# A change to a kernel

A Trainium2 kernel in Tile. Each change is traced through the code before it is run; then its result is given, and at the end why.

## The inputs

From the reference program:

~~~python
D_MODEL = 1024
BATCH = 1
SEQ = 1024
DEPTH = 2
EXPAND = 2
D_INNER = EXPAND * D_MODEL
N_HEADS = 8
HEAD_QK = D_MODEL // N_HEADS
HEAD_V = D_INNER // N_HEADS
QK_W = N_HEADS * HEAD_QK
CONV_K = 4
CHUNK = 64
NORM_EPS = 1e-6
N_MIXERS = 2
N_GDN = (DEPTH + 1) // 2
N_MLSTM = DEPTH // 2
GDN_IN = 2 * QK_W + 2 * D_INNER + 2 * N_HEADS
MLSTM_IN = 2 * QK_W + 3 * D_INNER + 2 * N_HEADS
kernel_name = 'hybrid_gdn_mlstm_interleaved'
_drawn_inputs = setup_inputs
def setup_inputs(seed: int = 0) -> dict:
    key = jax.random.key(seed)
    ks = jax.random.split(key, 16)
    nrm = jax.random.normal
    x = nrm(ks[0], (BATCH, SEQ, D_MODEL), jnp.float32)
    norm_w = 1.0 + 0.02 * nrm(ks[1], (DEPTH, D_MODEL), jnp.float32)
    final_norm_w = 1.0 + 0.02 * nrm(ks[2], (D_MODEL,), jnp.float32)
    gdn_w_in = nrm(ks[3], (N_GDN, D_MODEL, GDN_IN), jnp.float32) * D_MODEL ** -0.5
    gdn_conv_w = nrm(ks[4], (N_GDN, CONV_K, 2 * QK_W + D_INNER), jnp.float32) * CONV_K ** -0.5
    gdn_a_log = jnp.log(jax.random.uniform(ks[5], (N_GDN, N_HEADS), jnp.float32, 1.0, 16.0))
    dt = jnp.exp(jax.random.uniform(ks[6], (N_GDN, N_HEADS), jnp.float32, jnp.log(1e-3), jnp.log(1e-1)))
    gdn_dt_bias = dt + jnp.log(-jnp.expm1(-dt))
    gdn_norm_w = 1.0 + 0.02 * nrm(ks[7], (N_GDN, HEAD_V), jnp.float32)
    gdn_w_out = nrm(ks[8], (N_GDN, D_INNER, D_MODEL), jnp.float32) * D_INNER ** -0.5
    mlstm_w_in = nrm(ks[9], (N_MLSTM, D_MODEL, MLSTM_IN), jnp.float32) * D_MODEL ** -0.5
    mlstm_conv_w = nrm(ks[10], (N_MLSTM, CONV_K, 2 * QK_W), jnp.float32) * CONV_K ** -0.5
    mlstm_i_bias = 0.1 * nrm(ks[11], (N_MLSTM, N_HEADS), jnp.float32)
    mlstm_f_bias = jnp.linspace(3.0, 6.0, N_HEADS, dtype=jnp.float32)[None, :] + 0.1 * nrm(ks[12], (N_MLSTM, N_HEADS), jnp.float32)
    mlstm_norm_w = 1.0 + 0.02 * nrm(ks[13], (N_MLSTM, HEAD_V), jnp.float32)
    mlstm_w_out = nrm(ks[14], (N_MLSTM, D_INNER, D_MODEL), jnp.float32) * D_INNER ** -0.5
    return {'x': x, 'norm_w': norm_w, 'final_norm_w': final_norm_w,
            'gdn_w_in': gdn_w_in, 'gdn_conv_w': gdn_conv_w, 'gdn_a_log': gdn_a_log, 'gdn_dt_bias': gdn_dt_bias,
            'gdn_norm_w': gdn_norm_w, 'gdn_w_out': gdn_w_out,
            'mlstm_w_in': mlstm_w_in, 'mlstm_conv_w': mlstm_conv_w, 'mlstm_i_bias': mlstm_i_bias,
            'mlstm_f_bias': mlstm_f_bias, 'mlstm_norm_w': mlstm_norm_w, 'mlstm_w_out': mlstm_w_out}
def setup_inputs(seed=0):
    import zlib
    import numpy as np
    out = dict(_drawn_inputs(seed))
    spreads = {}
    factors = {'final_norm_w': 7.719, 'gdn_norm_w': 5.015, 'mlstm_i_bias': 64.0, 'mlstm_norm_w': 33.368}
    for name, (base, spread) in spreads.items():
        noise = np.random.default_rng([zlib.crc32(name.encode()), seed]).standard_normal(out[name].shape)
        drawn = base * np.exp(spread * noise) if base else spread * noise
        out[name] = __import__('jax').numpy.asarray(drawn.astype(out[name].dtype))
    for name, factor in factors.items():
        out[name] = (out[name] * factor).astype(out[name].dtype)
    return out
~~~

## The kernel

This version passes the check below.

~~~python
from contextlib import ExitStack
import concourse.bass as bass
import concourse.tile as tile
from concourse import mybir
from concourse.masks import make_identity
from concourse._compat import with_exitstack
F32 = mybir.dt.float32
F32R = mybir.dt.float32r
BF16 = mybir.dt.bfloat16
AF = mybir.ActivationFunctionType
ALU = mybir.AluOpType
AX = mybir.AxisListType
PSUM = bass.MemoryType.PSUM
P = 128
T = 1024
D = 1024
NT = T // P
KT = D // P
H = 8
DK = 128
DV = 256
ET = DV // P
QK = H * DK
DI = H * DV
EPS = 1e-6
NEG = -1e30
BLK = 32
NB = P // BLK
DIAG = BLK * P + BLK
HT = 4
TH = HT * P
@with_exitstack
def hybrid_kernel(ctx, tc, x_in, norm_w, final_norm_w, gdn_w_in, gdn_conv_w, gdn_a_log, gdn_dt_bias, gdn_norm_w,
                  gdn_w_out, mlstm_w_in, mlstm_conv_w, mlstm_i_bias, mlstm_f_bias, mlstm_norm_w, mlstm_w_out, out):
    nc = tc.nc
    mm = nc.tensor.matmul
    V, A, G = nc.vector, nc.scalar, nc.gpsimd
    const = ctx.enter_context(tc.tile_pool(name="const", bufs=1))
    big = ctx.enter_context(tc.tile_pool(name="big", bufs=1))
    wp = ctx.enter_context(tc.tile_pool(name="wp", bufs=2))
    hp = ctx.enter_context(tc.tile_pool(name="hp", bufs=2))
    sp = ctx.enter_context(tc.tile_pool(name="sp", bufs=2))
    dp = ctx.enter_context(tc.tile_pool(name="dp", bufs=1, space=bass.MemoryType.DRAM))
    pw = ctx.enter_context(tc.tile_pool(name="pw", bufs=8, space=PSUM))
    banks = {"p": 2, "b": 2, "c": 2, "d": 2}
    def pwork(name, tag="b"):
        return pw.tile([P, 512], F32, tag=tag, bufs=banks[tag], name=name)
    x = [big.tile([P, D], F32, name=f"x{c}") for c in range(NT)]
    for c in range(NT):
        nc.sync.dma_start(x[c], x_in[0, c * P:(c + 1) * P, :])
        if c == 0:
            nw0 = wp.tile([P, D], F32, tag="wraw", bufs=2, name="nw0")
            nc.sync.dma_start(nw0, norm_w[0].partition_broadcast(P))
    ident = const.tile([P, P], F32, name="ident")
    make_identity(nc, ident)
    ones = const.tile([P, P], F32, name="ones")
    G.memset(ones, 1.0)
    tri = sp.tile([P, P], F32, tag="sqr", bufs=1, name="tri")
    G.affine_select(tri, ones, pattern=[[1, P]], compare_op=ALU.is_ge, fill=0.0, base=0, channel_multiplier=-1)
    tail = sp.tile([P, P], F32, tag="xs", bufs=1, name="tail")
    G.affine_select(tail, ones, pattern=[[-1, P]], compare_op=ALU.is_gt, fill=0.0, base=0, channel_multiplier=1)
    cmask = const.tile([P, P], F32, name="cmask")
    G.memset(cmask, 0.0)
    G.affine_select(cmask, cmask, pattern=[[1, P]], compare_op=ALU.is_ge, fill=NEG, base=0, channel_multiplier=-1)
    def block_mask(name, blocks):
        m = const.tile([P, P], F32, name=name)
        G.memset(m, 0.0)
        for j0, j1, i0, i1 in blocks:
            G.memset(m[:, i0:i1], 1.0)
            for base, step in ((-j0, 1), (j1 - 1, -1)):
                G.affine_select(m[:, i0:i1], m[:, i0:i1], pattern=[[0, i1 - i0]], compare_op=ALU.is_ge, fill=0.0,
                                base=base, channel_multiplier=step)
        return m
    dmask = block_mask("dmask", [(b, b + BLK, b, b + BLK) for b in range(0, P, BLK)])
    lmask = {s: block_mask(f"lmask{s}", [(b, b + s, b + s, b + 2 * s) for b in range(0, P, 2 * s)]) for s in (32, 64)}
    mhalf = const.tile([P, 8], F32, name="mhalf")
    G.memset(mhalf, -0.5)
    phalf = const.tile([P, 8], F32, name="phalf")
    G.memset(phalf, 0.5)
    junk = const.tile([P, 512], BF16, name="junk")
    def columns(src_rows, n, name):
        rows = sp.tile([n, P], F32, tag="w", name=f"{name}_rows")
        nc.scalar.dma_start(rows, src_rows)
        ps = pwork(f"{name}_ps")
        nc.tensor.transpose(ps[:, :n], rows, ident[:n, :n])
        cols = const.tile([P, n], F32, name=name)
        V.tensor_copy(cols, ps[:, :n])
        return cols
    gcw = columns(gdn_conv_w[0].rearrange("t (c p) -> (t c) p", p=P), 4 * 32, "gcw")
    mcw = columns(mlstm_conv_w[0].rearrange("t (c p) -> (t c) p", p=P), 4 * 16, "mcw")
    gnw = columns(gdn_norm_w[0].rearrange("(e p) -> e p", p=P), ET, "gnw")
    mnw = columns(mlstm_norm_w[0].rearrange("(e p) -> e p", p=P), ET, "mnw")
    alog = const.tile([P, H], F32, name="alog")
    nc.scalar.dma_start(alog, gdn_a_log[0].partition_broadcast(P))
    dtb = const.tile([P, H], F32, name="dtb")
    nc.scalar.dma_start(dtb, gdn_dt_bias[0].partition_broadcast(P))
    ibias = const.tile([P, H], F32, name="ibias")
    nc.scalar.dma_start(ibias, mlstm_i_bias[0].partition_broadcast(P))
    fbias = const.tile([P, H], F32, name="fbias")
    nc.scalar.dma_start(fbias, mlstm_f_bias[0].partition_broadcast(P))
    h_hi = big.tile([P, KT, T], F32R, name="h_hi")
    h_lo = big.tile([P, KT, T], F32R, name="h_lo")
    def rstd_of(c, name):
        s2 = sp.tile([P, 2], F32, tag="s2", bufs=4, name=f"{name}_s2")
        ss = sp.tile([P, 1], F32, tag="ss", bufs=8, name=f"{name}_ss")
        for i in range(2):
            A.activation(junk, x[c][:, i * 512:(i + 1) * 512], AF.Square, accum_out=s2[:, i:i + 1])
        V.tensor_tensor(ss, s2[:, 0:1], s2[:, 1:2], ALU.add)
        V.tensor_scalar(ss, ss, 1.0 / D, EPS, ALU.mult, ALU.add)
        G.tensor_tensor(ss, ss, mhalf[:, :1], ALU.pow)
        return ss
    def load_row(src, name):
        t = wp.tile([P, D], F32, tag="wraw", bufs=2, name=name)
        nc.sync.dma_start(t, src.partition_broadcast(P))
        return t
    def prenorm(layer, nw):
        for c in range(NT):
            rstd = rstd_of(c, f"n{layer}_{c}")
            dst = slice(c * P, (c + 1) * P)
            for i in range(2):
                ps = pwork(f"hT{layer}_{c}_{i}", "p").rearrange("p (k t) -> p k t", k=4)
                hn = hp.tile([P, 512], F32, tag="acc", bufs=3, name=f"hn{layer}_{c}_{i}")
                s = slice(i * 512, (i + 1) * 512)
                V.scalar_tensor_tensor(hn, x[c][:, s], rstd, nw[:, s], ALU.mult, ALU.mult)
                for k in range(4):
                    nc.tensor.transpose(ps[:, k, :], hn[:, k * P:(k + 1) * P], ident)
                ks = slice(i * 4, i * 4 + 4)
                A.copy(h_hi[:, ks, dst], ps)
                V.tensor_tensor(h_lo[:, ks, dst], ps, h_hi.bitcast(F32)[:, ks, dst], ALU.subtract)
    def load_w(src, shape, name):
        raw = wp.tile(shape, F32, tag="wraw", bufs=2, name=f"{name}_raw")
        nc.sync.dma_start(raw, src)
        return raw
    def split(raw, name):
        shape = list(raw.shape)
        hi = wp.tile(shape, F32R, tag="ws_hi", bufs=3, name=f"{name}_hi")
        lo = wp.tile(shape, F32R, tag="ws_lo", bufs=3, name=f"{name}_lo")
        A.copy(hi, raw)
        V.tensor_tensor(lo, raw, hi.bitcast(F32), ALU.subtract)
        return hi, lo
    def proj_t(w, c0, n, name):
        shape = [P, KT, n]
        raw = load_w(w[:, c0:c0 + n].rearrange("(k p) n -> p k n", p=P), shape, name)
        parts = [split(raw[:, kh * 4:kh * 4 + 4, :], f"{name}_{kh}") for kh in range(2)]
        res = []
        for half in range(2):
            ps = pwork(f"{name}_ps{half}", "p")
            ts = slice(half * TH, (half + 1) * TH)
            for k in range(KT):
                hi, lo = parts[k // 4]
                for i, (w_, h_) in enumerate(((hi, h_hi), (hi, h_lo), (lo, h_hi))):
                    mm(ps[:n, :], w_[:, k % 4, :], h_[:, k, ts], start=k == 0 and i == 0, stop=k == KT - 1 and i == 2)
            res.append(ps)
        return res
    def conv_silu(pss, cw, ntile, tl, dsts, name):
        col = lambda tap: cw[:, tap * ntile + tl:tap * ntile + tl + 1]
        last = None
        for half, (ps, dst) in enumerate(zip(pss, dsts)):
            A.activation(dst, ps, AF.Copy, scale=col(3))
            if half == 0:
                last = sp.tile([P, 3], F32, tag="last", bufs=3, name=f"{name}_last")
                V.tensor_copy(last, ps[:, TH - 3:])
            for d in (1, 2, 3):
                V.scalar_tensor_tensor(dst[:, d:], ps[:, :TH - d], col(3 - d), dst[:, d:], ALU.mult, ALU.add)
                if half:
                    V.scalar_tensor_tensor(dst[:, :d], last[:, 3 - d:], col(3 - d), dst[:, :d], ALU.mult, ALU.add)
            A.activation(dst, dst, AF.Silu)
    def conv_qk(w, cw, ntile, h, st, name):
        for nm, c0, tl in (("k", QK + h * DK, H + h), ("q", h * DK, h)):
            ps = proj_t(w, c0, P, f"{name}{nm}{h}")
            st[nm] = [hp.tile([P, TH], F32, tag=nm, bufs=3, name=f"{name}{nm}T{h}_{half}") for half in range(2)]
            conv_silu(ps, cw, ntile, tl, st[nm], f"{name}{nm}{h}")
    def load_wout(w, h, nw, name):
        res = []
        for e in range(ET):
            r0 = h * DV + e * P
            raw = load_w(w[r0:r0 + P, :], [P, D], f"{name}_{e}")
            hi = wp.tile([P, D], F32R, tag=f"wo_hi{e}", bufs=1, name=f"{name}_hi{e}")
            lo = wp.tile([P, D], F32R, tag=f"wo_lo{e}", bufs=1, name=f"{name}_lo{e}")
            A.activation(hi, raw, AF.Copy, scale=nw[:, e:e + 1])
            V.scalar_tensor_tensor(lo, raw, nw[:, e:e + 1], hi.bitcast(F32), ALU.mult, ALU.subtract)
            res.append((hi, lo))
        return res
    def gate_and_out(o_ps, r, gate, wo, c, name):
        g = sp.tile([P, DV], F32, tag="g", name=f"{name}_g")
        A.activation(g, o_ps[:, :DV], AF.Copy, scale=r)
        gp = pwork(f"{name}_gp", "d")
        for e in range(ET):
            nc.tensor.transpose(gp[:, e * P:(e + 1) * P], g[:, e * P:(e + 1) * P], ident)
        g3 = g.rearrange("p (e t) -> p e t", e=ET)
        V.tensor_tensor(g3, gp[:, :DV].rearrange("p (e t) -> p e t", e=ET), gate[:, :, c * P:(c + 1) * P], ALU.mult)
        ghi = sp.tile([P, ET, P], F32R, tag="ghi", name=f"{name}_ghi")
        glo = sp.tile([P, ET, P], F32R, tag="glo", name=f"{name}_glo")
        A.copy(ghi, g3)
        V.tensor_tensor(glo, g3, ghi.bitcast(F32), ALU.subtract)
        for s in range(0, D, 512):
            ps = pwork(f"{name}_out{s}", "d")
            n = 0
            for e in range(ET):
                hi, lo = wo[e]
                for a, b in ((ghi, hi), (ghi, lo), (glo, hi)):
                    mm(ps, a[:, e, :], b[:, s:s + 512], start=n == 0, stop=n == 3 * ET - 1)
                    n += 1
            V.tensor_tensor(x[c][:, s:s + 512], x[c][:, s:s + 512], ps, ALU.add)
    def rms_factor(o_ps, extra, name):
        r = sp.tile([P, 1], F32, tag="r", bufs=4, name=f"{name}_r")
        A.activation(junk[:, :DV], o_ps[:, :DV], AF.Square, accum_out=r)
        V.scalar_tensor_tensor(r, r, 1.0 / DV, extra, ALU.mult, ALU.add)
        G.tensor_tensor(r, r, mhalf[:, :1], ALU.pow)
        return r
    def log1p_exp_neg_abs(t, name):
        mk = lambda s: sp.tile([P, H * NT], F32, tag=f"lp_{s}", bufs=1, name=f"{name}_{s}")
        z, s, s2, p = mk("z"), mk("s"), mk("s2"), mk("p")
        V.scalar_tensor_tensor(z, t, -1.0, t, ALU.mult, ALU.max)
        A.activation(z, z, AF.Exp, scale=-1.0)
        V.tensor_scalar(s, z, 2.0, None, ALU.add)
        V.reciprocal(s, s)
        V.tensor_tensor(s, s, z, ALU.mult)
        V.tensor_tensor(s2, s, s, ALU.mult)
        V.tensor_scalar(p, s2, 1.0 / 17, None, ALU.mult)
        for n in (15, 13, 11, 9, 7, 5, 3):
            V.scalar_tensor_tensor(p, p, 1.0 / n, s2, ALU.add, ALU.mult)
        V.scalar_tensor_tensor(p, p, 1.0, s, ALU.add, ALU.mult)
        V.tensor_scalar(p, p, 2.0, None, ALU.mult)
        return p
    hc = lambda t: t.rearrange("p (h c) -> p h c", c=NT)
    prenorm(0, nw0)
    GA = 2 * QK + 2 * DI
    def gate_columns(w, c0, name):
        n = 2 * H
        raw = load_w(w[:, c0:c0 + n].rearrange("(k p) n -> p k n", p=P), [P, KT, n], name)
        wg = sp.tile([P, KT, 2 * n], F32R, tag="wg", bufs=1, name=f"{name}_w")
        A.copy(wg[:, :, :n], raw)
        V.tensor_tensor(wg[:, :, n:], raw, wg.bitcast(F32)[:, :, :n], ALU.subtract)
        gt_ps = pwork(f"{name}_t")
        for half in range(2):
            ps = pwork(f"{name}_ps{half}", "p")
            for k in range(KT):
                for i, h_ in enumerate((h_hi, h_lo)):
                    mm(ps[:2 * n, :], wg[:, k, :], h_[:, k, half * TH:(half + 1) * TH], start=k == 0 and i == 0,
                       stop=k == KT - 1 and i == 1)
            row = hp.tile([2 * n, TH], F32, tag="acc", bufs=3, name=f"{name}_row{half}")
            A.copy(row, ps[:2 * n, :])
            for c in range(HT):
                c_ = (half * HT + c) * 2 * n
                nc.tensor.transpose(gt_ps[:, c_:c_ + 2 * n], row[:, c * P:(c + 1) * P], ident[:2 * n, :2 * n])
        parts = gt_ps[:, :NT * 2 * n].rearrange("p (c n) -> p n c", c=NT)
        res = sp.tile([P, n, NT], F32, tag="gcols", bufs=1, name=f"{name}_c")
        V.tensor_copy(res, parts[:, :n, :])
        V.tensor_tensor(res, res, parts[:, n:, :], ALU.add)
        return res
    NG = H * NT
    gt = gate_columns(gdn_w_in[0], GA, "ggate")
    gk = lambda name: const.tile([P, H * NT], F32, name=name)
    a_t, beta = gk("a_t"), gk("beta")
    V.tensor_tensor(hc(a_t), gt[:, :H, :], dtb.unsqueeze(2).to_broadcast([P, H, NT]), ALU.add)
    A.activation(hc(beta), gt[:, H:, :], AF.Exp, scale=-1.0)
    V.tensor_scalar(beta, beta, 1.0, None, ALU.add)
    V.reciprocal(beta, beta)
    lp = log1p_exp_neg_abs(a_t, "sp")
    V.scalar_tensor_tensor(a_t, a_t, 0.0, lp, ALU.max, ALU.add)
    A.activation(alog, alog, AF.Exp)
    V.scalar_tensor_tensor(hc(a_t), hc(a_t), -1.0, alog.unsqueeze(2).to_broadcast([P, H, NT]), ALU.mult, ALU.mult)
    gcs, nlam, ekd, dec = gk("gcs"), gk("nlam"), gk("ekd"), gk("dec")
    cum = pwork("cum")
    mm(cum[:, :NG], tri, a_t, start=True, stop=True)
    mm(cum[:, NG:2 * NG], tail, a_t, start=True, stop=True)
    mm(cum[:, 2 * NG:3 * NG], ones, a_t, start=True, stop=True)
    V.tensor_copy(gcs, cum[:, :NG])
    A.activation(nlam, cum[:, :NG], AF.Exp)
    V.tensor_scalar(nlam, nlam, -1.0, None, ALU.mult)
    A.activation(ekd, cum[:, NG:2 * NG], AF.Exp)
    A.activation(dec, cum[:, 2 * NG:3 * NG], AF.Exp)
    gr_ps = pwork("gr_ps")
    nc.tensor.transpose(gr_ps[:NG, :P], gcs, ident)
    gr_sb = sp.tile([NG, P], F32, tag="rr", bufs=1, name="gr_sb")
    V.tensor_copy(gr_sb, gr_ps[:NG, :P])
    g_dram = dp.tile([H, T], F32, name="g_dram")
    nc.sync.dma_start(g_dram.rearrange("h (c t) -> (h c) t", t=P), gr_sb)
    def to_tokens(t, v, e, name):
        vp = pwork(name)
        for c in range(HT):
            nc.tensor.transpose(vp[:, c * P:(c + 1) * P], t[:, c * P:(c + 1) * P], ident)
        A.copy(v[:, :, e * P:(e + 1) * P], vp.rearrange("p (c d) -> p c d", c=HT))
    def gdn_v(h, st):
        st["v"] = [hp.tile([P, HT, DV], F32, tag="v", bufs=2, name=f"gv{h}_h{half}") for half in range(2)]
        for e in range(ET):
            ps = proj_t(gdn_w_in[0], 2 * QK + h * DV + e * P, P, f"gv{h}_{e}")
            t = [hp.tile([P, TH], F32, tag="acc", bufs=3, name=f"gvT{h}_{e}_{half}") for half in range(2)]
            conv_silu(ps, gcw, 32, 2 * H + 2 * h + e, t, f"gv{h}_{e}")
            for half in range(2):
                to_tokens(t[half], st["v"][half], e, f"gvp{h}_{e}_{half}")
        for half, v in enumerate(st["v"]):
            V.tensor_tensor(v, v, st["irk"][:, half * HT:half * HT + HT].unsqueeze(2).to_broadcast([P, HT, DV]),
                            ALU.mult)
    def gdn_z(h, st):
        st["gate"] = hp.tile([P, ET, T], F32, tag="gate", bufs=1, name=f"gz{h}")
        for e in range(ET):
            ps = proj_t(gdn_w_in[0], 2 * QK + DI + h * DV + e * P, P, f"gzp{h}_{e}")
            for half in range(2):
                A.activation(st["gate"][:, e, half * TH:(half + 1) * TH], ps[half], AF.Silu)
    def gdn_prepare(h, st):
        sk = sp.tile([P, NT], F32, tag="sk", name=f"sk{h}")
        sq = sp.tile([P, NT], F32, tag="sq", name=f"sq{h}")
        b = sp.tile([P, NT], F32, tag="b", name=f"b{h}")
        irk = sp.tile([P, NT], F32, tag="irk", name=f"irk{h}")
        eq = sp.tile([P, NT], F32, tag="eq", name=f"eq{h}")
        nb = sp.tile([P, NT], F32, tag="nb", name=f"nb{h}")
        st.update(b=b, eq=eq, irk=irk, kd=[], at=[], nt=[], tt=[])
        nd = sp.tile([NB * NT, BLK, BLK], F32, tag="nd", bufs=1, name=f"nd{h}")
        for half in range(2):
            q, k = st["q"][half], st["k"][half]
            g0 = h * NT + half * HT
            hs, gs = slice(half * HT, half * HT + HT), slice(g0, g0 + HT)
            for nm, t, s in (("k", k, sk), ("q", q, sq)):
                tp = pwork(f"tp{nm}{h}_{half}")
                for c in range(HT):
                    nc.tensor.transpose(tp[:, c * P:(c + 1) * P], t[:, c * P:(c + 1) * P], ident)
                junk = sp.tile([P, TH], F32, tag="sqr", bufs=1, name=f"sqr{nm}{h}_{half}")
                A.activation(junk, tp, AF.Square)
                V.tensor_reduce(s[:, hs], junk.rearrange("p (c d) -> p c d", c=HT), AX.X, ALU.add)
                if nm == "k":
                    kd = hp.tile([P, HT, P], F32, tag="kd", bufs=2, name=f"kd{h}_{half}")
                    V.tensor_tensor(kd, tp.rearrange("p (c d) -> p c d", c=HT),
                                    ekd[:, gs].unsqueeze(2).to_broadcast([P, HT, P]), ALU.mult)
                    st["kd"].append(kd)
            V.tensor_scalar(sk[:, hs], sk[:, hs], EPS, None, ALU.add)
            V.reciprocal(b[:, hs], sk[:, hs])
            V.tensor_tensor(b[:, hs], b[:, hs], beta[:, gs], ALU.mult)
            V.tensor_scalar(nb[:, hs], b[:, hs], -1.0, None, ALU.mult)
            G.tensor_tensor(irk[:, hs], sk[:, hs], phalf[:, :HT], ALU.pow)
            V.tensor_scalar(eq[:, hs], sq[:, hs], 1e-6, EPS * DK, ALU.add, ALU.mult)
            grow_b = hp.tile([P, TH], F32, tag="rowb", bufs=1, name=f"growb{h}_{half}")
            nc.sync.dma_start(grow_b, g_dram[h, half * TH:(half + 1) * TH].partition_broadcast(P))
            at = hp.tile([P, HT, P], F32, tag="at", bufs=3, name=f"at{h}_{half}")
            nt = hp.tile([P, HT, P], F32, tag="nt", bufs=2, name=f"nt{h}_{half}")
            for c in range(HT):
                V.scalar_tensor_tensor(at[:, c, :], grow_b[:, c * P:(c + 1) * P], gcs[:, g0 + c:g0 + c + 1],
                                       cmask, ALU.subtract, ALU.min)
            A.activation(at, at, AF.Exp)
            for c2 in range(0, HT, 2):
                gq = pwork(f"gq{h}_{half}_{c2}").rearrange("p (c n i) -> p c n i", c=2, n=2)
                for c in range(2):
                    s_ = slice((c2 + c) * P, (c2 + c + 1) * P)
                    mm(gq[:, c, 0, :], k[:, s_], k[:, s_], start=True, stop=True)
                    mm(gq[:, c, 1, :], k[:, s_], q[:, s_], start=True, stop=True)
                for c in range(2):
                    cc = c2 + c
                    V.scalar_tensor_tensor(nt[:, cc, :], gq[:, c, 0, :], nb[:, half * HT + cc:half * HT + cc + 1],
                                           at[:, cc, :], ALU.mult, ALU.mult)
                V.tensor_tensor(at[:, c2:c2 + 2, :], gq[:, :, 1, :], at[:, c2:c2 + 2, :], ALU.mult)
            st["at"].append(at)
            st["nt"].append(nt)
            nt_dram = dp.tile([HT, NB * DIAG], F32, tag="nt", bufs=2, name=f"nt_dram{h}_{half}")
            nc.sync.dma_start(nt_dram[:, :P * P].rearrange("c (p i) -> p c i", i=P), nt)
            diag = nt_dram.rearrange("c (b r) -> c b r", r=DIAG)[:, :, :BLK * P]
            diag = diag.rearrange("c b (j i) -> c b j i", i=P)[:, :, :, :BLK]
            for c in range(HT):
                p0 = (half * HT + c) * NB
                nc.sync.dma_start(nd[p0:p0 + NB], diag[c])
            A.activation(grow_b, grow_b, AF.Exp)
            V.tensor_tensor(q, q, grow_b, ALU.mult)
        for j in range(1, BLK - 1):
            n = BLK - 1 - j
            pr = sp.tile([NB * NT, BLK * BLK // 4], F32, tag="pr", bufs=1, name=f"pr{h}_{j}")
            pr = pr[:, :j * n].rearrange("p (c r) -> p c r", c=j)
            G.tensor_tensor(pr, nd[:, :j, j:j + 1].to_broadcast([NB * NT, j, n]),
                            nd[:, j:j + 1, j + 1:].to_broadcast([NB * NT, j, n]), ALU.mult)
            G.tensor_tensor(nd[:, :j, j + 1:], nd[:, :j, j + 1:], pr, ALU.add)
        G.memset(nd.rearrange("p c r -> p (c r)")[:, ::BLK + 1], 1.0)
        st["tb"] = dp.tile([2, HT, P, BLK], F32, tag="tb", bufs=2, name=f"tb_dram{h}")
        nc.sync.dma_start(st["tb"].rearrange("h c (b j) i -> (h c b) (j i)", j=BLK), nd.rearrange("p c r -> p (c r)"))
    def gdn_merge(h, st):
        for half in range(2):
            nt = st["nt"][half]
            td = sp.tile([P, HT, BLK], F32, tag="td", bufs=1, name=f"td{h}_{half}")
            nc.sync.dma_start(td, st["tb"][half].rearrange("c p i -> p c i"))
            tt = hp.tile([P, HT, P], F32, tag="tt", bufs=2, name=f"tt{h}_{half}")
            V.tensor_tensor(tt.rearrange("p c (b i) -> p c b i", i=BLK),
                            td.unsqueeze(2).to_broadcast([P, HT, NB, BLK]),
                            dmask.rearrange("p (b i) -> p b i", i=BLK).unsqueeze(1).to_broadcast([P, HT, NB, BLK]),
                            ALU.mult)
            t_ = sp.tile([P, HT, P], F32, tag="t", bufs=1, name=f"t{h}_{half}")
            V.transpose(t_, tt)
            def minus_m_t(s):
                mt = sp.tile([P, HT, P], F32, tag="sqr", bufs=1, name=f"mt{h}_{half}_{s}")
                V.tensor_tensor(mt, nt, lmask[s].unsqueeze(1).to_broadcast([P, HT, P]), ALU.mult)
                xp = pwork(f"xp{h}_{half}_{s}").rearrange("p (c i) -> p c i", c=HT)
                for c in range(HT):
                    mm(xp[:, c, :], mt[:, c, :], t_[:, c, :], start=True, stop=True)
                return xp
            xp = minus_m_t(32)
            xs = sp.tile([P, HT, P], F32, tag="xs", bufs=1, name=f"xs{h}_{half}")
            A.copy(xs, xp)
            yp = pwork(f"yp{h}_{half}").rearrange("p (c i) -> p c i", c=HT)
            yt = pwork(f"yt{h}_{half}").rearrange("p (c i) -> p c i", c=HT)
            for c in range(HT):
                mm(yp[:, c, :], tt[:, c, :], xs[:, c, :], start=True, stop=True)
            for c in range(HT):
                mm(yt[:, c, :], xs[:, c, :], tt[:, c, :], start=True, stop=True)
            V.tensor_tensor(t_, t_, yp, ALU.add)
            V.tensor_tensor(tt, tt, yt, ALU.add)
            xp = minus_m_t(64)
            xs = sp.tile([P, HT, 64], F32, tag="xs", bufs=1, name=f"xl{h}_{half}")
            A.copy(xs, xp[:, :, :64])
            yt = pwork(f"yl{h}_{half}").rearrange("p (c i) -> p c i", c=HT)
            for c in range(HT):
                mm(yt[:64, c, :64], xs[:, c, :], tt[:, c, 64:], start=True, stop=True)
            A.copy(tt[:64, :, 64:], yt[:64, :, :64])
            st["tt"].append(tt)
    def gdn_scan(h, st, wo):
        S = None
        for c in range(NT):
            half, cc = divmod(c, HT)
            q, k = st["q"][half], st["k"][half]
            s_ = slice(cc * P, (cc + 1) * P)
            col = lambda t: t[:, h * NT + c:h * NT + c + 1]
            v = st["v"][half][:, cc, :]
            if S is None:
                rr = v
            else:
                ks = pwork(f"ks{h}_{c}", "c")
                mm(ks[:, :DV], k[:, s_], S, start=True, stop=True)
                rr = sp.tile([P, DV], F32, tag="rr", bufs=1, name=f"rr{h}_{c}")
                V.scalar_tensor_tensor(rr, ks[:, :DV], col(nlam), v, ALU.mult, ALU.add)
            yp = pwork(f"y{h}_{c}", "c")
            mm(yp[:, :DV], st["tt"][half][:, cc, :], rr, start=True, stop=True)
            w = sp.tile([P, DV], F32, tag="w", name=f"w{h}_{c}")
            A.activation(w, yp[:, :DV], AF.Copy, scale=st["b"][:, c:c + 1])
            Sn = None
            if c < NT - 1:
                spn = pwork(f"sn{h}_{c}", "c")
                mm(spn[:, :DV], st["kd"][half][:, cc, :], w, start=True, stop=True)
                Sn = sp.tile([P, DV + 1], F32, tag="S", name=f"S{h}_{c}")[:, :DV]
                if S is None:
                    V.tensor_copy(Sn, spn[:, :DV])
                else:
                    V.scalar_tensor_tensor(Sn, S, col(dec), spn[:, :DV], ALU.mult, ALU.add)
            op = pwork(f"o{h}_{c}", "c")
            if S is not None:
                mm(op[:, :DV], q[:, s_], S, start=True, stop=False)
            mm(op[:, :DV], st["at"][half][:, cc, :], w, start=S is None, stop=True)
            S = Sn
            r = rms_factor(op, st["eq"][:, c:c + 1], f"g{h}_{c}")
            gate_and_out(op, r, st["gate"], wo, c, f"go{h}_{c}")
    def gdn_head(h):
        st = {}
        conv_qk(gdn_w_in[0], gcw, 32, h, st, "g")
        gdn_prepare(h, st)
        gdn_v(h, st)
        gdn_merge(h, st)
        gdn_z(h, st)
        return st
    st = gdn_head(0)
    for h in range(H):
        wo = load_wout(gdn_w_out[0], h, gnw, f"gwo{h}")
        gdn_scan(h, st, wo)
        if h < H - 1:
            st = gdn_head(h + 1)
    prenorm(1, load_row(norm_w[1], "nw1"))
    MG = 2 * QK + 3 * DI
    w1 = mlstm_w_in[0]
    mt_ = gate_columns(w1, MG, "mgate")
    ig, lf = gk("ig"), gk("lf")
    V.tensor_tensor(hc(ig), mt_[:, :H, :], ibias.unsqueeze(2).to_broadcast([P, H, NT]), ALU.add)
    V.tensor_tensor(hc(lf), mt_[:, H:, :], fbias.unsqueeze(2).to_broadcast([P, H, NT]), ALU.add)
    lp = log1p_exp_neg_abs(lf, "ls")
    V.scalar_tensor_tensor(lf, lf, 0.0, lp, ALU.min, ALU.subtract)
    rp = pwork("rp")
    nc.tensor.transpose(rp[:NG, :P], ig, ident)
    nc.tensor.transpose(rp[:NG, P:2 * P], lf, ident)
    igr, lfr, b_r, m_r, mx = (sp.tile([NG, P], F32, tag=t, bufs=n, name=f"row{i}") for i, (t, n) in
                              enumerate((("w", 2), ("w", 2), ("g", 2), ("g", 2), ("rr", 1))))
    V.tensor_copy(igr, rp[:NG, :P])
    V.tensor_copy(lfr, rp[:NG, P:2 * P])
    V.tensor_tensor_scan(b_r, ones[:NG, :], lfr, 0.0, ALU.mult, ALU.add)
    V.tensor_tensor_scan(m_r, lfr, igr, NEG, ALU.add, ALU.max)
    ep = pwork("ep")
    nc.tensor.transpose(ep[:1, :NG], b_r[:, P - 1:P], ident[:NG, :NG])
    nc.tensor.transpose(ep[:1, NG:2 * NG], m_r[:, P - 1:P], ident[:NG, :NG])
    er = hp.tile([1, 2 * NG], F32, tag="acc", bufs=3, name="er")
    V.tensor_copy(er, ep[:1, :2 * NG])
    me = sp.tile([1, NG], F32, tag="me", bufs=1, name="me")
    G.memset(me, 0.0)
    for h in range(H):
        o = h * NT
        V.tensor_tensor_scan(me[:, o + 1:o + NT], er[:, o:o + NT - 1], er[:, NG + o:NG + o + NT - 1], 0.0, ALU.add,
                             ALU.max)
    mc = pwork("mc")
    nc.tensor.transpose(mc[:NG, :1], me, ident[:1, :1])
    mp = sp.tile([NG, 1], F32, tag="mp", bufs=1, name="mp")
    V.tensor_copy(mp, mc[:NG, :1])
    V.scalar_tensor_tensor(m_r, b_r, mp, m_r, ALU.add, ALU.max)
    V.tensor_tensor(igr, igr, b_r, ALU.subtract)
    V.tensor_tensor(b_r, b_r, m_r, ALU.subtract)
    A.activation(lfr, b_r, AF.Exp, bias=mp)
    A.activation(mx, igr, AF.Exp, bias=b_r[:, P - 1:P])
    A.activation(m_r, m_r, AF.Exp, scale=-1.0)
    m_dram = dp.tile([2, NG, P], F32, name="m_dram")
    nc.sync.dma_start(m_dram[0], b_r)
    nc.sync.dma_start(m_dram[1], lfr)
    mrow = m_dram.rearrange("n (h c) t -> n h (c t)", c=NT)
    alpha, wkey, em = gk("alpha"), gk("wkey"), gk("em")
    for src, dst, scale in ((igr, alpha, 1.0), (mx, wkey, DK ** -0.5), (m_r, em, 1.0)):
        tp = pwork(f"cols_{dst.name}")
        nc.tensor.transpose(tp[:, :NG], src, ident[:NG, :NG])
        V.tensor_scalar(dst, tp[:, :NG], scale, None, ALU.mult)
    def mlstm_project(h):
        st = {"v": []}
        conv_qk(w1, mcw, 16, h, st, "m")
        for half in range(2):
            va = hp.tile([P, HT, DV + 1], F32, tag="v", bufs=2, name=f"mv{h}_h{half}")
            G.memset(va[:, :, DV:DV + 1], 1.0)
            st["v"].append(va)
        for e in range(ET):
            ps = proj_t(w1, 2 * QK + h * DV + e * P, P, f"mv{h}_{e}")
            for half in range(2):
                t = hp.tile([P, TH], F32, tag="acc", bufs=3, name=f"mvT{h}_{e}_{half}")
                A.copy(t, ps[half])
                to_tokens(t, st["v"][half], e, f"mvp{h}_{e}_{half}")
        return st
    def mlstm_gate(h, st):
        gate = hp.tile([P, ET, T], F32, tag="gate", bufs=1, name=f"mg{h}")
        st["gate"] = gate
        for e in range(ET):
            ps = proj_t(w1, 2 * QK + DI + h * DV + e * P, P, f"mog{h}_{e}")
            for half in range(2):
                A.activation(gate[:, e, half * TH:(half + 1) * TH], ps[half], AF.Sigmoid)
            ps = proj_t(w1, 2 * QK + 2 * DI + h * DV + e * P, P, f"mz{h}_{e}")
            for half in range(2):
                hs = slice(half * TH, (half + 1) * TH)
                sz = hp.tile([P, TH], F32, tag="acc", bufs=3, name=f"msz{h}_{e}_{half}")
                A.activation(sz, ps[half], AF.Silu)
                V.tensor_tensor(gate[:, e, hs], gate[:, e, hs], sz, ALU.mult)
    def mlstm_prepare(h, st):
        st.update(kd=[], at=[], int=[])
        for half in range(2):
            q, k = st["q"][half], st["k"][half]
            hs = slice(half * TH, (half + 1) * TH)
            g0 = h * NT + half * HT
            rho_b = hp.tile([P, TH], F32, tag="rowb", bufs=1, name=f"rhob{h}_{half}")
            nc.sync.dma_start(rho_b, mrow[0, h, hs].partition_broadcast(P))
            int_b = hp.tile([P, TH], F32, tag="tt", bufs=2, name=f"intb{h}_{half}")
            nc.sync.dma_start(int_b, mrow[1, h, hs].partition_broadcast(P))
            tp = pwork(f"mtp{h}_{half}")
            for c in range(HT):
                nc.tensor.transpose(tp[:, c * P:(c + 1) * P], k[:, c * P:(c + 1) * P], ident)
            kd = hp.tile([P, HT, P], F32, tag="kd", bufs=2, name=f"mkd{h}_{half}")
            V.tensor_tensor(kd, tp.rearrange("p (c d) -> p c d", c=HT),
                            wkey[:, g0:g0 + HT].unsqueeze(2).to_broadcast([P, HT, P]), ALU.mult)
            at = hp.tile([P, HT, P], F32, tag="at", bufs=3, name=f"mat{h}_{half}")
            for c in range(HT):
                V.scalar_tensor_tensor(at[:, c, :], rho_b[:, c * P:(c + 1) * P], alpha[:, g0 + c:g0 + c + 1], cmask,
                                       ALU.add, ALU.min)
            A.activation(at, at, AF.Exp)
            gp_ = pwork(f"mg{h}_{half}").rearrange("p (c i) -> p c i", c=HT)
            for c in range(HT):
                s_ = slice(c * P, (c + 1) * P)
                mm(gp_[:, c, :], k[:, s_], q[:, s_], start=True, stop=True)
            V.scalar_tensor_tensor(at, gp_, DK ** -0.5, at, ALU.mult, ALU.mult)
            V.tensor_tensor(q, q, int_b, ALU.mult)
            st["kd"].append(kd)
            st["at"].append(at)
            st["int"].append(int_b)
    def mlstm_scan(h, st, wo):
        S = None
        for c in range(NT):
            half, cc = divmod(c, HT)
            q = st["q"][half]
            s_ = slice(cc * P, (cc + 1) * P)
            va = st["v"][half][:, cc, :]
            op = pwork(f"mo{h}_{c}", "c")
            if S is not None:
                mm(op[:, :DV + 1], q[:, s_], S, start=True, stop=False)
            mm(op[:, :DV + 1], st["at"][half][:, cc, :], va, start=S is None, stop=True)
            if c < NT - 1:
                spn = pwork(f"msn{h}_{c}", "c")
                mm(spn[:, :DV + 1], st["kd"][half][:, cc, :], va, start=True, stop=True)
                Sn = sp.tile([P, DV + 1], F32, tag="S", name=f"mS{h}_{c}")
                if S is None:
                    V.tensor_copy(Sn, spn[:, :DV + 1])
                else:
                    last = (cc + 1) * P
                    V.scalar_tensor_tensor(Sn, S, st["int"][half][:, last - 1:last], spn[:, :DV + 1], ALU.mult, ALU.add)
                S = Sn
            den = sp.tile([P, 1], F32, tag="den", bufs=4, name=f"den{h}_{c}")
            nq = sp.tile([P, 1], F32, tag="nq", bufs=4, name=f"nq{h}_{c}")
            V.tensor_copy(nq, op[:, DV:DV + 1])
            V.scalar_tensor_tensor(den, nq, -1.0, nq, ALU.mult, ALU.max)
            V.tensor_tensor(den, den, em[:, h * NT + c:h * NT + c + 1], ALU.max)
            V.scalar_tensor_tensor(den, den, EPS, den, ALU.mult, ALU.mult)
            r = rms_factor(op, den, f"m{h}_{c}")
            gate_and_out(op, r, st["gate"], wo, c, f"mo{h}_{c}")
    st = mlstm_project(0)
    mlstm_prepare(0, st)
    for h in range(H):
        mlstm_gate(h, st)
        wo = load_wout(mlstm_w_out[0], h, mnw, f"mwo{h}")
        mlstm_scan(h, st, wo)
        if h < H - 1:
            st = mlstm_project(h + 1)
            mlstm_prepare(h + 1, st)
    fw = load_row(final_norm_w, "fw")
    for c in range(NT):
        rstd = rstd_of(c, f"f{c}")
        V.scalar_tensor_tensor(x[c], x[c], rstd, fw, ALU.mult, ALU.mult)
        nc.sync.dma_start(out[0, c * P:(c + 1) * P, :], x[c])
_INS = ['x', 'norm_w', 'final_norm_w', 'gdn_w_in', 'gdn_conv_w', 'gdn_a_log', 'gdn_dt_bias', 'gdn_norm_w', 'gdn_w_out',
        'mlstm_w_in', 'mlstm_conv_w', 'mlstm_i_bias', 'mlstm_f_bias', 'mlstm_norm_w', 'mlstm_w_out']
_OUTS = [((1, T, D), 'float32')]
def kernel(**inputs):
    import numpy as _np
    import concourse.bacc as _bacc
    from concourse.bass_utils import run_bass_kernel_spmd as _run
    nc = _bacc.Bacc("TRN2", target_bir_lowering=False, num_devices=1, dynamic_dma_scratch_size=1024)
    arrays, args = {}, []
    for name in _INS:
        a = _np.ascontiguousarray(inputs[name])
        arrays[f"in_{name}_dram"] = a
        args.append(nc.dram_tensor(f"in_{name}_dram", a.shape, mybir.dt.from_np(a.dtype), kind="ExternalInput").ap())
    for i, (shape, dtype) in enumerate(_OUTS):
        dt = mybir.dt.from_np(_np.dtype(dtype))
        args.append(nc.dram_tensor(f"out_{i}_dram", shape, dt, kind="ExternalOutput").ap())
    with tile.TileContext(nc, schedule_with_timeline_sim=True) as tc:
        hybrid_kernel(tc, *args)
    r = _run(nc, [arrays], core_ids=[0])
    return r.results[0]["out_0_dram"]
~~~

## The check

Each version is built for the chip and then run in the instruction-level simulator with its race detector on. The run must end, and the outputs must be finite and agree with the reference within bounds. A version can fail by a data race, a semaphore race, a deadlock, NaN or inf, wrong values, a read of memory that it has not written, or a refusal by the build. The simulator fills memory that was never written with NaN and refuses most reads of bytes that still belong to an earlier tile. Tile gives a tile its slot at its first write; tiles of one tag take their slots in the order in which the code first writes them, while other ready work may be reordered; a deadlock over slots is found when the kernel is built. The race detector takes semaphore waits and drains, with what follows from them, as order. Queue order serves between TensorE's matmuls and transposes, except in the row-tile case below; on another engine it does not order a compute instruction's write after an earlier compute instruction's read, whatever the distance. It also counts as data races, when nothing orders them, two engines on one PSUM bank and 32-partition quadrant, reads included; two matmuls from different row tiles of one tiling mode into one bank and quadrant; and two Pool instructions in which different Q7 cores both read or both write the same 16 partitions, the cores being counted from each operand's start partition. A wait on an engine's compute instruction covers its earlier compute instructions. Most reads of SBUF or PSUM bytes last written under another tensor's name are refused, padding included.

## Change 1, to the kernel above

~~~diff
--- before.py
+++ after.py
@@ -55,9 +55,9 @@
     make_identity(nc, ident)
     ones = const.tile([P, P], F32, name="ones")
     G.memset(ones, 1.0)
-    tri = sp.tile([P, P], F32, tag="sqr", bufs=1, name="tri")
+    tri = sp.tile([P, P], F32, tag="g", name="tri")
     G.affine_select(tri, ones, pattern=[[1, P]], compare_op=ALU.is_ge, fill=0.0, base=0, channel_multiplier=-1)
-    tail = sp.tile([P, P], F32, tag="xs", bufs=1, name="tail")
+    tail = sp.tile([P, P], F32, tag="g", name="tail")
     G.affine_select(tail, ones, pattern=[[-1, P]], compare_op=ALU.is_gt, fill=0.0, base=0, channel_multiplier=1)
     cmask = const.tile([P, P], F32, name="cmask")
     G.memset(cmask, 0.0)
@@ -78,6 +78,7 @@
     phalf = const.tile([P, 8], F32, name="phalf")
     G.memset(phalf, 0.5)
     junk = const.tile([P, 512], BF16, name="junk")
+    junk_o = const.tile([P, DV], BF16, name="junk_o")
     def columns(src_rows, n, name):
         rows = sp.tile([n, P], F32, tag="w", name=f"{name}_rows")
         nc.scalar.dma_start(rows, src_rows)
@@ -136,7 +137,7 @@
         hi = wp.tile(shape, F32R, tag="ws_hi", bufs=3, name=f"{name}_hi")
         lo = wp.tile(shape, F32R, tag="ws_lo", bufs=3, name=f"{name}_lo")
         A.copy(hi, raw)
-        V.tensor_tensor(lo, raw, hi.bitcast(F32), ALU.subtract)
+        G.tensor_tensor(lo, raw, hi.bitcast(F32), ALU.subtract)
         return hi, lo
     def proj_t(w, c0, n, name):
         shape = [P, KT, n]
@@ -188,7 +189,7 @@
         for e in range(ET):
             nc.tensor.transpose(gp[:, e * P:(e + 1) * P], g[:, e * P:(e + 1) * P], ident)
         g3 = g.rearrange("p (e t) -> p e t", e=ET)
-        V.tensor_tensor(g3, gp[:, :DV].rearrange("p (e t) -> p e t", e=ET), gate[:, :, c * P:(c + 1) * P], ALU.mult)
+        V.tensor_tensor(g3, gp[:, :DV].rearrange("p (e t) -> p e t", e=ET), gate[c // HT][:, :, c % HT * P:(c % HT + 1) * P], ALU.mult)
         ghi = sp.tile([P, ET, P], F32R, tag="ghi", name=f"{name}_ghi")
         glo = sp.tile([P, ET, P], F32R, tag="glo", name=f"{name}_glo")
         A.copy(ghi, g3)
@@ -204,13 +205,12 @@
             V.tensor_tensor(x[c][:, s:s + 512], x[c][:, s:s + 512], ps, ALU.add)
     def rms_factor(o_ps, extra, name):
         r = sp.tile([P, 1], F32, tag="r", bufs=4, name=f"{name}_r")
-        A.activation(junk[:, :DV], o_ps[:, :DV], AF.Square, accum_out=r)
+        A.activation(junk_o, o_ps[:, :DV], AF.Square, accum_out=r)
         V.scalar_tensor_tensor(r, r, 1.0 / DV, extra, ALU.mult, ALU.add)
         G.tensor_tensor(r, r, mhalf[:, :1], ALU.pow)
         return r
     def log1p_exp_neg_abs(t, name):
-        mk = lambda s: sp.tile([P, H * NT], F32, tag=f"lp_{s}", bufs=1, name=f"{name}_{s}")
-        z, s, s2, p = mk("z"), mk("s"), mk("s2"), mk("p")
+        z, s, s2, p = (sp.tile([P, H * NT], F32, tag=t, bufs=1, name=f"{name}_{t}") for t in ("t", "xs", "sqr", "pr"))
         V.scalar_tensor_tensor(z, t, -1.0, t, ALU.mult, ALU.max)
         A.activation(z, z, AF.Exp, scale=-1.0)
         V.tensor_scalar(s, z, 2.0, None, ALU.add)
@@ -229,7 +229,7 @@
     def gate_columns(w, c0, name):
         n = 2 * H
         raw = load_w(w[:, c0:c0 + n].rearrange("(k p) n -> p k n", p=P), [P, KT, n], name)
-        wg = sp.tile([P, KT, 2 * n], F32R, tag="wg", bufs=1, name=f"{name}_w")
+        wg = sp.tile([P, KT, 2 * n], F32R, tag="nd", bufs=1, name=f"{name}_w")
         A.copy(wg[:, :, :n], raw)
         V.tensor_tensor(wg[:, :, n:], raw, wg.bitcast(F32)[:, :, :n], ALU.subtract)
         gt_ps = pwork(f"{name}_t")
@@ -245,7 +245,7 @@
                 c_ = (half * HT + c) * 2 * n
                 nc.tensor.transpose(gt_ps[:, c_:c_ + 2 * n], row[:, c * P:(c + 1) * P], ident[:2 * n, :2 * n])
         parts = gt_ps[:, :NT * 2 * n].rearrange("p (c n) -> p n c", c=NT)
-        res = sp.tile([P, n, NT], F32, tag="gcols", bufs=1, name=f"{name}_c")
+        res = sp.tile([P, n, NT], F32, tag="td", bufs=1, name=f"{name}_c")
         V.tensor_copy(res, parts[:, :n, :])
         V.tensor_tensor(res, res, parts[:, n:, :], ALU.add)
         return res
@@ -294,11 +294,11 @@
             V.tensor_tensor(v, v, st["irk"][:, half * HT:half * HT + HT].unsqueeze(2).to_broadcast([P, HT, DV]),
                             ALU.mult)
     def gdn_z(h, st):
-        st["gate"] = hp.tile([P, ET, T], F32, tag="gate", bufs=1, name=f"gz{h}")
+        st["gate"] = [hp.tile([P, ET, TH], F32, tag="gate", bufs=3, name=f"gz{h}_{half}") for half in range(2)]
         for e in range(ET):
             ps = proj_t(gdn_w_in[0], 2 * QK + DI + h * DV + e * P, P, f"gzp{h}_{e}")
             for half in range(2):
-                A.activation(st["gate"][:, e, half * TH:(half + 1) * TH], ps[half], AF.Silu)
+                A.activation(st["gate"][half][:, e, :], ps[half], AF.Silu)
     def gdn_prepare(h, st):
         sk = sp.tile([P, NT], F32, tag="sk", name=f"sk{h}")
         sq = sp.tile([P, NT], F32, tag="sq", name=f"sq{h}")
@@ -359,7 +359,7 @@
                 p0 = (half * HT + c) * NB
                 nc.sync.dma_start(nd[p0:p0 + NB], diag[c])
             A.activation(grow_b, grow_b, AF.Exp)
-            V.tensor_tensor(q, q, grow_b, ALU.mult)
+            G.tensor_tensor(q, q, grow_b, ALU.mult)
         for j in range(1, BLK - 1):
             n = BLK - 1 - j
             pr = sp.tile([NB * NT, BLK * BLK // 4], F32, tag="pr", bufs=1, name=f"pr{h}_{j}")
@@ -520,18 +520,16 @@
                 to_tokens(t, st["v"][half], e, f"mvp{h}_{e}_{half}")
         return st
     def mlstm_gate(h, st):
-        gate = hp.tile([P, ET, T], F32, tag="gate", bufs=1, name=f"mg{h}")
-        st["gate"] = gate
+        st["gate"] = gate = [hp.tile([P, ET, TH], F32, tag="gate", bufs=3, name=f"mg{h}_{half}") for half in range(2)]
         for e in range(ET):
             ps = proj_t(w1, 2 * QK + DI + h * DV + e * P, P, f"mog{h}_{e}")
             for half in range(2):
-                A.activation(gate[:, e, half * TH:(half + 1) * TH], ps[half], AF.Sigmoid)
+                A.activation(gate[half][:, e, :], ps[half], AF.Sigmoid)
             ps = proj_t(w1, 2 * QK + 2 * DI + h * DV + e * P, P, f"mz{h}_{e}")
             for half in range(2):
-                hs = slice(half * TH, (half + 1) * TH)
                 sz = hp.tile([P, TH], F32, tag="acc", bufs=3, name=f"msz{h}_{e}_{half}")
                 A.activation(sz, ps[half], AF.Silu)
-                V.tensor_tensor(gate[:, e, hs], gate[:, e, hs], sz, ALU.mult)
+                V.tensor_tensor(gate[half][:, e, :], gate[half][:, e, :], sz, ALU.mult)
     def mlstm_prepare(h, st):
         st.update(kd=[], at=[], int=[])
         for half in range(2):
~~~

### Trace

1. The diff, hunk by hunk.
 - `tri` and `tail` leave the one-slot tags `sqr` and `xs` for tag `g` (2 slots of 1024 B, set by `[P, DV]`).
 - `junk_o`, a `[P, DV]` BF16 tile (512 B), is added in `const`.
 - In `split`, the `lo` subtraction moves from VectorE to Pool.
 - `gate_and_out` indexes a list of two gate halves.
 - `rms_factor` dumps its squares into `junk_o`.
 - `log1p_exp_neg_abs` takes slots of `t`, `xs`, `sqr`, `pr` instead of four `lp_` tags.
 - `wg` goes to tag `nd`, and `res` goes to tag `td`.
 - `gdn_z` and `mlstm_gate` make two `[P, ET, TH]` tiles per head, tag `gate`, 3 slots instead of one of `[P, ET, T]`.
 - `q*grow_b` in `gdn_prepare` moves to Pool.
 - No PSUM tile changes its tag or shape.

2. SBUF bytes per partition, new version.
 - `const`: ident, ones, cmask, dmask and two lmasks 3072; halves 64; junk 1024; junk_o 512; gcw 512; mcw 256; gnw and mnw 64 padded; four bias tiles 128; eleven 64-column tiles 2816. Sum 8448.
 - `big`: 32768 + 65536 = 98304.
 - `wp`: wraw 8192, ws_hi 6144, ws_lo 6144, wo 16384. Sum 36864.
 - `hp`: acc, k, q, at at 6144 each = 24576; v 2 × 4128 = 8256; gate 3 × 4096 = 12288; kd 4096; rowb 2048; nt 4096; tt 4096. Sum 59456.
 - `sp`: sqr, xs, t 6144; w 2048; g 2048; ghi and glo 4096; rr 1024; nd 4096; pr 1024; td 512; S 2 × 1056 = 2112; me 256; six per-head columns 384; s2, r, den, nq at four slots of 32 = 512; ss 256; last 96; mp 32. Sum 24640.
 The total is 227712.

3. Is that too much? The Trainium skill's SBUF page gives 224 KiB active, less the DMA-descriptor scratch. The kernel sets `dynamic_dma_scratch_size=1024`. Taken as bytes per partition, that leaves 229376 − 1024 = 228352. The margin is 640 B. Against the passing version the change is +4096 (gate) + 512 (junk_o) − 1024 (lp) − 1024 (wg) − 512 (gcols) = +2048. It fits by this sum, narrowly; a small hidden constant allocation of a few hundred bytes would still fit.

4. Do the moved tiles fit their slots? `tri` and `tail` need 512 of 1024 B. The lp tiles need 256 B in 2048, 2048, 2048 and 1024 B. `wg` is 8·32·4 = 1024 B in `nd`'s 4096. `res` is 16·8·4 = 512 B in `td`'s 4·32·4 = 512, an exact match. No tag grows.

5. Tag `g` order: `tri`, `tail`, then `g` of head 0, c = 0. Both early tiles are last read by `mm(cum[:, :NG], tri, ...)` and `mm(cum[:, NG:2 * NG], tail, ...)`. The third `g` write is in `gdn_scan(0)`, whose inputs `gcs`, `dec`, `ekd` come from `cum`. So the release precedes the need. Does anything between use tag `g`? Before the first scan, no. Later `b_r` and `m_r` come after all 64 scan tiles and are read out before the mLSTM scan begins. No cycle.

6. Do the lp tiles collide with `tri` or `tail`, which once held `sqr` and `xs`? In `log1p_exp_neg_abs(a_t, "sp")`, `tri` is still alive, because `cum` follows. With `tri` and `tail` in `g`, the `xs` and `sqr` slots are free, so the calculation of `a_t` does not wait for a matmul that itself needs `a_t`. That cycle would have existed without the first hunk. First writes are z, s, s2, p, each in its own tag, and `lp` dies at the `a_t` update. The next tiles in these tags are `sqrk0_0`, `pr0_1`, `t0_0` and `xs0_0`, all later. For `ls` the previous users are head 7's, already finished in code order. In the generator `t` names the tag inside its own scope: the argument `t` of the function is shadowed only inside the generator, so `V.scalar_tensor_tensor(z, t, ...)` still reads the input.

7. `wg` in `nd`: both halves are written, `wg[:, :, :n]` by ScalarE and the rest by VectorE, before the matmuls, and it dies after them. `nd0` follows and is filled by eight DMAs of four partitions each, which covers its 32 partitions × 1024 elements before Pool reads. Are leftovers of `wg` read? `nd` has only 32 partitions, and all of them are rewritten. `res` in `td` is written whole by `V.tensor_copy(res, parts[:, :n, :])`, and read by `a_t` and `beta` before `td0_0`. Layer 1 repeats this after head 7. `pr` slices of j·n ≤ 240 elements are written before they are read.

8. Gate slots. Head 0 takes slots 0 and 1; head 1 takes 2, then 0; head 2 takes 1, then 2. Head 1's second half waits until `gdn_scan(0)` has read `gate[0]` for c = 0..3. While it waits, `gz1_0` holds slot 2 and a `p` bank holds half 1. Does scan 0 need a `p` bank or a third gate slot? It uses tags `c` and `d` and the `sp` tags `rr`, `w`, `S`, `r`, `g`, `ghi`, `glo`. `load_wout(0)` takes its `wraw` slots before head 1's loads in code order. So the scan proceeds, and the waiter gets its slot. `mlstm_gate(0)` follows head 7's scan, and `mlstm_gate(h + 1)` follows `mlstm_scan(h)`. No deadlock.

9. Gate indices. `c % HT * P` parses as `(c % HT) * P`. At c = 0: tile 0, columns 0:128. At c = 3: tile 0, 384:512. At c = 4: tile 1, 0:128. At c = 7: tile 1, 384:512. The old positions 512..1023 are the second half. In the writers, both e = 0 and e = 1 fill `gate[half][:, e, :]` over 512 columns, matching `ps[half]`. mLSTM writes Sigmoid first, then multiplies by `sz` in place. The dropped `hs` has no other user in that function, and `mlstm_prepare` defines its own.

10. Pool `split`. `raw` is an SBUF slice of `wraw`, `hi` is F32R in SBUF viewed as F32, and `lo` is F32R in SBUF. No operand is in PSUM, which the skill's GPSIMD page forbids to Pool. The subtraction is computed in fp32, and the output dtype is as before. Is an F32R output from Pool refused? The Trainium skill does not say; the printed code has no other Pool write of that dtype, so some risk remains. Correctness of the value needs only that `lo` be raw − hi to reduced precision.

11. Order for the Pool subtraction: it waits on ScalarE's `A.copy(hi, raw)` and the load; the matmuls wait on Pool; `wraw` is reused after both readers finish. Tile tracks these accesses and emits the waits. Two unordered Pool instructions in which differing cores both read or both write one group of partitions would race, but `raw`, `hi`, `lo`, `q` and `grow_b` all start at partition 0 with 128 rows, and `nd`, `pr`, `mhalf` also start at 0. For these operands core k always serves 16k..16k+15.

12. Pool `q*grow_b`: both are `[P, TH]` F32 in SBUF. It must follow PE's reads of `q` in `tpq` and `gq`, and ScalarE's `Exp` on `grow_b`. These are dependencies on tracked tiles. The next `growb` in the one-slot tag waits for the Pool read by slot release. The scan's `mm(op..., q[:, s_], S, ...)` reads after it. The in-place multiply is elementwise.

13. `junk_o` is written whole by each `AF.Square` and never read; its accumulator is `r`. Both it and `junk` are written only by ScalarE, and Tile tracks the repeated writes. In `gdn_prepare` the local `junk` is another tile and is unchanged. PSUM reads keep their engines, so banks gain no new sharer.

14. Weighing: indices, slots, writers and orders all close. What remains is the 640 B margin and the F32R output from Pool; both would be build refusals, and neither is shown by a printed line. The riskiest new access is the wait of `gz1_1` for head 0's first gate half, closed by `gdn_scan(h, st, wo)` standing before `gdn_head(h + 1)` and using no `p` bank. The forecast is a pass.

Verdict before the run: it passes the check (chance of passing: 86 in 100).

### Result

The version passed the check.

## Why change 1 passed

A near version deadlocked:

~~~text
DeadlockException: Deadlock detected!
Tile sp_xs_438 (needed by I-443, InstTensorScalarPtr from kernel.py::216) is waiting for a slot of tag 'xs' of pool 'sp' (bufs=1); all of that tag's slots are held by tail_102.
Tile gvT0_1_1_999 (needed by I-1007, InstActivation from kernel.py::160) is waiting for a slot of tag 'acc' of pool 'hp' (bufs=3); all of that tag's slots are held by gvT0_0_0_909, gvT0_0_1_910, gvT0_1_0_998.
Tile gzp1_0_raw_2238 (needed by I-2239, InstDMACopy from kernel.py::133) is waiting for a slot of tag 'wraw' of pool 'wp' (bufs=2); all of that tag's slots are held by gv1_0_raw_1972, gv1_1_raw_2061.
[cut]
~~~

From that version to this one:

~~~diff
--- before.py
+++ after.py
@@ -56,7 +56,7 @@
     ones = const.tile([P, P], F32, name="ones")
     G.memset(ones, 1.0)
-    tri = sp.tile([P, P], F32, tag="sqr", bufs=1, name="tri")
+    tri = sp.tile([P, P], F32, tag="g", name="tri")
     G.affine_select(tri, ones, pattern=[[1, P]], compare_op=ALU.is_ge, fill=0.0, base=0, channel_multiplier=-1)
-    tail = sp.tile([P, P], F32, tag="xs", bufs=1, name="tail")
+    tail = sp.tile([P, P], F32, tag="g", name="tail")
     G.affine_select(tail, ones, pattern=[[-1, P]], compare_op=ALU.is_gt, fill=0.0, base=0, channel_multiplier=1)
     cmask = const.tile([P, P], F32, name="cmask")
~~~

The place most easily broken is the reuse of tags inside `log1p_exp_neg_abs`. Its `s` and `s2` now take `xs` and `sqr`, which have one slot each. In the kernel before the change those slots belonged to `tail` and `tri`, and the four scratch tiles had private `lp_` tags, so nothing met.

The lines that keep it right are `tri = sp.tile([P, P], F32, tag="g", name="tri")` and the same for `tail`. Tag `g` has two slots, one for each, and its next tile is first written in `gdn_scan`. That comes after `cum`, whose matmuls are the last readers of `tri` and `tail`.

The near version leaves them in `sqr` and `xs`. There `V.tensor_scalar(s, z, 2.0, None, ALU.add)` needs the slot held by `tail`. `tail` is released only after `mm(cum[:, NG:2 * NG], tail, a_t, ...)`, and `a_t` needs `lp`, which is computed from `s`. The message shows this: `sp_xs_438`, needed by I-443, waits for tag `xs`, "held by tail_102". The `acc` and `wraw` waits are likely knock-on.

`tri` in `sqr` would close the same cycle through `s2` (not run alone). The deciding rule, which the message bears out, is that a slot is freed only when its holder's readers are done. Nothing from the near version reaches a chip.

The trace in hindsight. Step 6 decided it: it names the cycle "a matmul that itself needs `a_t`" and says it would exist without the first hunk, which the near version's run confirms for `tail`; step 5 closes the new home in `g`. The sums recount: 227712 B, margin 640 B, growth 2048 B, 64 scan tiles, `pr` at most 240 elements. Step 14 ranks the `gate` wait as riskiest, while the near fault lay in the scratch tags. Two doubts were left open on builder behaviour, the F32R output from Pool (step 10) and the narrow space margin (step 3); the pass settles both for this build and simulator, not for the chip.

To carry over. When scratch tiles move into a one-slot tag, list that tag's earlier holders and check that none of their last readers depends on the scratch result. An early constant read by a later matmul is such a holder.
